# A change to a kernel

A Trainium2 kernel in Tile for eight cores. Each change is traced through the code before it is run; then its result is given, and at the end why.

## The inputs

From the reference program:

~~~python
D_MODEL = 1024
BATCH = 1
SEQ = 256
DEPTH = 1
GRID_W = 64
RET_HEADS = 4
RET_DK = 64
RET_DV = 64
NAT_HEADS = 4
NAT_DIM = 64
NAT_KH = 8
NAT_KW = 16
HGRN_HEADS = 4
HGRN_DK = 64
HGRN_DV = 64
DIFF_HEADS = 4
DIFF_DQK = 64
DIFF_DV = 128
N_BRANCH = 4
CHUNK = 64
Q_BLOCK = 128
N_EXPERTS = 64
TOP_K = 8
N_GROUPS = 8
TOPK_GROUPS = 4
EXPERT_HIDDEN = 256
SHARED_HIDDEN = 256
ROUTED_SCALE = 2.5
MOE_BLOCK = 128
EPS = 1e-5
MASK_VALUE = -1e30
ALPHA = (2.0 * DEPTH) ** 0.25
BETA = (8.0 * DEPTH) ** -0.25
RET_QK = RET_HEADS * RET_DK
RET_V = RET_HEADS * RET_DV
NAT_W = NAT_HEADS * NAT_DIM
HGRN_K = HGRN_HEADS * HGRN_DK
HGRN_V = HGRN_HEADS * HGRN_DV
DIFF_QK = DIFF_HEADS * 2 * DIFF_DQK
DIFF_V = DIFF_HEADS * DIFF_DV
SPLITS = (RET_QK, RET_QK, RET_V, RET_V,
          NAT_W, NAT_W, NAT_W,
          HGRN_K, HGRN_K, HGRN_K, HGRN_V, HGRN_V,
          DIFF_QK, DIFF_QK, DIFF_V)
IN_WIDTH = sum(SPLITS)
kernel_name = 'hybrid_gated_encoder_block'
def setup_float32(seed: int = 0) -> dict:
    key = jax.random.key(0)
    ks = iter(jax.random.split(key, 32))
    nrm = lambda shape, scale: scale * jax.random.normal(next(ks), shape, jnp.float32)
    L, D = DEPTH, D_MODEL
    return {
        'x': nrm((BATCH, SEQ, D), 1.0),
        'ln_in_g': 1.0 + nrm((D,), 0.02),
        'ln_in_b': nrm((D,), 0.02),
        'w_in': nrm((L, D, IN_WIDTH), D ** -0.5),
        'w_gate': nrm((L, D, N_BRANCH * D), D ** -0.5),
        'b_gate': nrm((L, N_BRANCH * D), 0.1),
        'w_br_ret': nrm((L, RET_V, D), RET_V ** -0.5),
        'w_br_nat': nrm((L, NAT_W, D), NAT_W ** -0.5),
        'w_br_hgrn': nrm((L, HGRN_V, D), HGRN_V ** -0.5),
        'w_br_diff': nrm((L, DIFF_V, D), DIFF_V ** -0.5),
        'w_out': nrm((L, D, D), BETA * D ** -0.5),
        'ret_gn': 1.0 + nrm((L, RET_HEADS, RET_DV), 0.02),
        'nat_rpb': nrm((L, NAT_HEADS, 2 * NAT_KH - 1, 2 * NAT_KW - 1), 0.1),
        'hgrn_lb': nrm((L, 2, HGRN_K), 1.0),
        'hgrn_gn': 1.0 + nrm((L, HGRN_HEADS, HGRN_DV), 0.02),
        'diff_lambda': nrm((L, 4, DIFF_DQK), 0.1),
        'diff_subln': 1.0 + nrm((L, DIFF_HEADS, DIFF_DV), 0.02),
        'ln1_g': 1.0 + nrm((L, D), 0.02),
        'ln1_b': nrm((L, D), 0.02),
        'w_router': nrm((L, D, N_EXPERTS), D ** -0.5),
        'router_bias': nrm((L, N_EXPERTS), 0.01),
        'w_e_gate': nrm((L, N_EXPERTS, D, EXPERT_HIDDEN), D ** -0.5),
        'w_e_up': nrm((L, N_EXPERTS, D, EXPERT_HIDDEN), D ** -0.5),
        'w_e_down': nrm((L, N_EXPERTS, EXPERT_HIDDEN, D), BETA * EXPERT_HIDDEN ** -0.5),
        'w_s_gate': nrm((L, D, SHARED_HIDDEN), D ** -0.5),
        'w_s_up': nrm((L, D, SHARED_HIDDEN), D ** -0.5),
        'w_s_down': nrm((L, SHARED_HIDDEN, D), BETA * SHARED_HIDDEN ** -0.5),
        'ln2_g': 1.0 + nrm((L, D), 0.02),
        'ln2_b': nrm((L, D), 0.02),
    }
def setup_float32(seed=0):
    import zlib
    import numpy as np
    out = dict(_drawn_inputs(seed))
    spreads = {}
    factors = {'ret_gn': 3.95,
     'nat_rpb': 3.574,
     'hgrn_gn': 4.619,
     'diff_subln': 3.894,
     'ln2_g': 3.112,
     'ln2_b': 2.739}
    for name, (base, spread) in spreads.items():
        noise = np.random.default_rng([zlib.crc32(name.encode()), seed]).standard_normal(out[name].shape)
        drawn = base * np.exp(spread * noise) if base else spread * noise
        out[name] = jnp.asarray(drawn.astype(out[name].dtype))
    for name, factor in factors.items():
        out[name] = (out[name] * factor).astype(out[name].dtype)
    return out
def setup_inputs():
    return {k: jnp.asarray(v).astype(jnp.bfloat16) for k, v in setup_float32(0).items()}
~~~

## The kernel

This version passes the check below. Parts that the changes do not touch are left out, as marked.

~~~python
import math
from contextlib import ExitStack
import concourse.bass as bass
from concourse import mybir
BF = mybir.dt.bfloat16
F32 = mybir.dt.float32
F16 = mybir.dt.float16
I32 = mybir.dt.int32
U16 = mybir.dt.uint16
AF = mybir.ActivationFunctionType
OP = mybir.AluOpType
AXX = mybir.AxisListType.X
G8 = [list(range(8))]
AX = ("core_a", "core_b", "hbm")
EPS = 1e-5
ALPHA = 2.0 ** 0.25
SL = 64
NB = 256 // SL - 1
NL = 6
SLOTS = [(0, 1024, 64), (256, 1280, 64), (2048, 3072, 128), (2304, 3136, 128), (768, 3584, 128),
         (2816, 3648, 128), (512, 1536, 64), (2560, 4096, 128), (1792, 4160, 128)]
def input_shard_spec():
    e = (None, AX, None, None)
    return {
        "w_e_gate": e, "w_e_up": e, "w_e_down": e,
        "w_br_ret": (None, None, AX), "w_br_nat": (None, None, AX),
        "w_br_hgrn": (None, None, AX), "w_br_diff": (None, None, AX),
        "w_out": (None, AX, None),
        "w_s_gate": (None, None, AX), "w_s_up": (None, None, AX), "w_s_down": (None, AX, None),
    }
def kernel(tc, ins, outs):
    with ExitStack() as st:
        _body(st, tc, ins, outs)
def _body(st, tc, ins, outs):
    nc = tc.nc
    V, A, PE, PL, SP = nc.vector, nc.scalar, nc.tensor, nc.gpsimd, nc.sync
    cp = st.enter_context(tc.sbuf_pool(name="cp", bufs=1))
    wk = st.enter_context(tc.sbuf_pool(name="wk", bufs=2))
    ps = st.enter_context(tc.psum_pool(name="ps", bufs=8))
    def T(shape, dt, name, tag=None):
        return cp.tile(shape, dt, name=name, tag=tag or name)
    def PS(name, dt=F32):
        return ps.tile([128, 512 if dt == F32 else 1024], dt, name=name, tag="ps")
    A.preload_act_table_set("natural_log_exp_and_others")
    pid = nc.partition_id()
    h = pid % 4
    isb = pid // 4
    jj = T([128, 64], I32, "jj")
    ii = T([128, 64], I32, "ii")
    PL.iota(jj[:], [[0, 64]], base=0, channel_multiplier=1)
    PL.iota(ii[:].rearrange("p (a b) -> p a b", a=2), [[0, 2], [1, 32]], base=0, channel_multiplier=0)
    cji = T([128, 64], I32, "cji")
    PL.iota(cji[:], [[1, 64]], base=0, channel_multiplier=0)
    id16 = T([128, 128], F16, "id16")
    idb = T([128, 128], BF, "idb")
    warm = T([128, 256], F16, "warm")
    for i, v in enumerate((id16, idb)):
        V.memset(v[:], 0.0)
        tc.keep_in_program_order(PL.affine_select(out=v[:], in_=v[:], pattern=[[1, 128]], compare_op=OP.not_equal, fill=1.0, base=0, channel_multiplier=-1))
    V.memset(warm[:], 0.0)
    x_sb = T([128, 2, 1024], BF, "x_sb", "pm")
    for t in range(2):
        SP.dma_start(out=x_sb[:, t, :], in_=ins["x"][0, t * 128:(t + 1) * 128, :])
    rows = T([64, 128], BF, "rows")
    V.memset(rows[32:64, :], 0.0)
    A.dma_start(out=rows[0:8, :], in_=ins["ln_in_g"][:].rearrange("(k p) -> k p", p=128))
    A.dma_start(out=rows[8:16, :], in_=ins["ln_in_b"][:].rearrange("(k p) -> k p", p=128))
    xo = T([128, 256], BF, "xo")
    for t in range(2):
        A.dma_start(out=xo[t * 64:(t + 1) * 64, :], in_=ins["x"][0, bass.ds(pid * 16 + t * 128, 16), :].rearrange("pp (q j) -> q pp j", q=4))
    wall = T([128, 8, 6144], BF, "wall")
    weg = lambda e: wall[:, e, 0:2048].rearrange("p (k n) -> p k n", k=8)
    weu = lambda e: wall[:, e, 2048:4096].rearrange("p (k n) -> p k n", k=8)
    wed = lambda e: wall[:, e, 4096:6144].rearrange("p (k n) -> p k n", k=2)
    chain = []
    def bulk(out, in_, depth=4):
        d = SP.dma_start(out=out, in_=in_)
        if len(chain) >= depth:
            tc.add_manual_dep(d.ins, chain[-depth].ins.name,
                              mybir.DependencyInfo(mybir.DependencyClass.Sync, mybir.DependencyReason.DATA),
                              reason="limit the transfers in flight")
        chain.append(d)
# ... lines 83 to 105 left out
    bulk(wo[:], ins["w_out"][0])
    wr = T([128, 8, 64], BF, "wr")
    bulk(wr[:], ins["w_router"][0].rearrange("(k p) n -> p k n", p=128))
    wsg = T([128, 8, 2, 32], BF, "wsg")
    bulk(wsg[:, :, 0, :], ins["w_s_gate"][0].rearrange("(k p) n -> p k n", p=128))
    bulk(wsg[:, :, 1, :], ins["w_s_up"][0].rearrange("(k p) n -> p k n", p=128))
    wsd = T([32, 1024], BF, "wsd")
    bulk(wsd[:], ins["w_s_down"][0])
    def load_expert(e):
        for hf in range(2):
            ks = slice(hf * 4, hf * 4 + 4)
            bulk(weg(e)[:, ks, :], ins["w_e_gate"][0, e].rearrange("(k p) n -> p k n", p=128)[:, ks, :])
            bulk(weu(e)[:, ks, :], ins["w_e_up"][0, e].rearrange("(k p) n -> p k n", p=128)[:, ks, :])
        for hf in range(2):
            bulk(wed(e)[:, hf, :], ins["w_e_down"][0, e].rearrange("(k p) n -> p k n", p=128)[:, hf, :])
# ... lines 121 to 142 left out
    hc = T([128, 3], F32, "hc")
    V.tensor_copy(hc[:].unsqueeze(1), hc4[:, bass.ds(h, 1), :])
    scr = wall[:, 5, :].bitcast(F32)
    dist = scr[:, 0:512].bitcast(I32)
# ... lines 147 to 179 left out
    V.memset(wps[0][:, 0:1], 0.0)
    def keep_warm(n, rhs=None):
        w = wps[0]
        rhs = warm[:] if rhs is None else rhs
        for i in range(n):
            tc.keep_in_program_order(PE.matmul(w[:, 0:256], lhsT=warm[:, 0:128], rhs=rhs, start=True, stop=True))
    thr = T([128, NL - 1], F32, "thr")
    for lv in range(1, NL):
# ... lines 188 to 202 left out
    for t in range(2):
# ... lines 204 to 207 left out
        A.activation(rstd[:, t:t + 1], lnv[:, t:t + 1], AF.Exp, scale=-0.5)
        V.tensor_scalar(xn[:, t, :], x_sb[:, t, :], mv[:, t, 0:1], rstd[:, t:t + 1], op0=OP.subtract, op1=OP.mult)
    cols = T([128, 64], F32, "cols")
    hT = T([128, 8, 256], F16, "hT", "hT")
    where = {0: (0, 0), 1: (0, 1), 2: (0, 2), 3: (0, 3), 4: (2, 0), 5: (1, 0), 6: (1, 1), 7: (1, 2)}
    KO = (0, 5, 1, 2, 6, 3, 7, 4)
    hcol = T([128, 6], F32, "hcol")
    def head_col(i):
        colp2 = PS("colp2", BF)
        PE.transpose(colp2[:, 0:64], rows[:], idb[0:64, 0:64])
        V.tensor_copy(cols[:, 16:64], colp2[:, 16:64])
        if i == 0:
            V.tensor_scalar(hcol[:, 0:1], cols[:, bass.ds(h + 48, 1)], 0.8, None, op0=OP.mult)
        else:
            V.tensor_copy(hcol[:, 1:2], cols[:, bass.ds(h + 52, 1)])
        for b in range(4):
            PL.tensor_scalar(hcol[:, 2 + b:3 + b], cols[:, bass.ds(pid + (16 + b * 8), 1)], -1.0, None, op0=OP.mult)
# ... lines 225 to 230 left out
    def gate_mm(b, ks):
        for k in ks:
            tc.keep_in_program_order(PE.matmul(gps[b // 2][:, (b % 2) * 256:(b % 2 + 1) * 256], lhsT=wgt[:, k, b, :], rhs=hT[:, k, :],
                                               start=(k == 0), stop=(k == 7)))
    def gates(half):
        hb = slice(half * 2, half * 2 + 2)
        lg = scr[:, 2048:3072].rearrange("p (b n) -> p b n", b=4)
        for b in (half * 2, half * 2 + 1):
            A.activation(lg[:, b, :], gps[half][:, (b % 2) * 256:(b % 2 + 1) * 256], AF.Exp, bias=hcol[:, 2 + b:3 + b], scale=-1.0)
        A.activation(lg[:, hb, :], lg[:, hb, :], AF.Ln, bias=1.0)
        return A.activation(gate[:, hb, :], lg[:, hb, :], AF.Exp, scale=-1.0)
    def rms_tail(oall, g_col, out, mult, v):
        osq = wk.tile([128, 256], BF, name="osq", bufs=1)
# ... lines 244 to 246 left out
        rs = wk.tile([128, 256], F32, name="rs", bufs=1)
        if mult is not None:
            tt = wk.tile([128, 256], F32, name="tt", tag="sg2", bufs=1)
            V.scalar_tensor_tensor(tt[:], oall, g_col, mult, op0=OP.mult, op1=OP.mult)
        A.activation(rs[:], msp[:, 0:256], AF.Ln, bias=epst[:])
        A.activation(rs[:], rs[:], AF.Exp, scale=-0.5)
        if mult is None:
            V.scalar_tensor_tensor(out, oall, g_col, rs[:], op0=OP.mult, op1=OP.mult)
        else:
            V.tensor_tensor(out, tt[:], rs[:], op=OP.mult)
    def proj(out, s, n, rhs_of_k):
        for k in KO:
            PE.matmul(out, lhsT=wq[:, k, s:s + n, :].rearrange("p s n -> p (s n)"), rhs=rhs_of_k(k), start=(k == KO[0]), stop=(k == KO[-1]))
    bsel = T([128, 128], F32, "bsel")
    def own_stats(z, after=None):
        s6 = wk.tile([128, 6], F32, name="s6")
        bn = V.bn_stats(s6[:], z)
        if after is not None:
            tc.add_manual_dep(bn.ins, after.ins.name, mybir.DependencyInfo(mybir.DependencyClass.Sync, mybir.DependencyReason.DATA),
                              reason="not ahead of the arms")
        m2 = wk.tile([128, 2], F32, name="m2")
        V.bn_aggr(m2[:], s6[:])
        V.scalar_tensor_tensor(m2[:, 1:2], m2[:, 0:1], m2[:, 0:1], m2[:, 1:2], op0=OP.mult, op1=OP.add)
        return m2
    def own_norm(z, m2, g, b, outs_, warm=0):
        sp = PS("stp")
        tc.keep_in_program_order(PE.matmul(sp[:, 0:2], lhsT=bsel[:], rhs=m2[:], start=True, stop=True))
        keep_warm(warm)
        m3 = wk.tile([128, 2], F32, name="m3")
        V.tensor_copy(m3[:], sp[:, 0:2])
        rs1 = wk.tile([128, 1], F32, name="rs1")
        V.scalar_tensor_tensor(rs1[:], m3[:, 0:1], m3[:, 0:1], m3[:, 1:2], op0=OP.mult, op1=OP.subtract)
        zn = wk.tile([128, 256], F32, name="zn", tag="PQ6", bufs=1)
        A.activation(rs1[:], rs1[:], AF.Ln, bias=epst[:], scale=-1.0)
        V.scalar_tensor_tensor(zn[:], z, m3[:, 0:1], g, op0=OP.subtract, op1=OP.mult)
        A.activation(rs1[:], rs1[:], AF.Exp, scale=-0.5)
        for o in outs_:
            V.scalar_tensor_tensor(o, zn[:], rs1[:], b, op0=OP.mult, op1=OP.add)
        return zn, rs1
    def split16(v, hl):
        V.tensor_copy(hl[0][:], v[:])
        V.tensor_tensor(hl[1][:], v[:], hl[0][:], op=OP.subtract)
    ah = T([128, 256], F32, "ah")
    ahl = [T([128, 256], F16, "ah_hi"), T([128, 256], F16, "ah_lo")]
    def own_in():
        b0 = V.tensor_scalar(bsi[:, 128:129], bsi[:, 128:129], 79, None, op0=OP.bitwise_and)
        bsf = T([128, 129], F32, "bsf")
        V.tensor_copy(bsf[:], bsi[:])
        V.tensor_scalar(bsel[:], bsf[:, 0:128], bsf[:, 128:129], 0.25, op0=OP.is_equal, op1=OP.mult)
        tc.add_manual_dep(b0.ins, after.ins.name, mybir.DependencyInfo(mybir.DependencyClass.Sync, mybir.DependencyReason.DATA),
                          reason="not ahead of the arms")
        return own_stats(xo[:], after)
    def own_in2():
        own_norm(xo[:], own_m2, vecs[:, 0, :], vecs[:, 1, :], [ah[:]], warm=18)
        V.tensor_scalar(ah[:], ah[:], ALPHA, None, op0=OP.mult)
        split16(ah, ahl)
    S32 = T([128, 2, 2, 32], F16, "S32")
    S128 = T([128, 2, 2, 128], F16, "S128")
    SX = T([128, 2, 128], F16, "SX")
# ... lines 306 to 311 left out
    def front(n):
        keep_warm(n)
        colp = PS("colp", BF)
        PE.transpose(colp[:, 0:16], rows[0:16, :], idb[0:16, 0:16])
        V.tensor_copy(cols[:, 0:16], colp[:, 0:16])
        tps = [PS("tpv", F16), PS("tpa", F16), PS("tpw", F16)]
        for t in range(2):
            for k in KO:
                i, c = where[k]
                c0 = c * 256 + t * 128
                PE.transpose(tps[i][:, c0:c0 + 128], xn[:, t, k * 128:(k + 1) * 128], id16[:])
            keep_warm(6 if t == 0 else 4)
        for k in KO:
            i, c = where[k]
            i = tps[i][:, c * 256:c * 256 + 256]
            if k < 5:
                pin(V.tensor_scalar(hT[:, k, :], i, cols[:, k:k + 1], cols[:, 8 + k:9 + k], op0=OP.mult, op1=OP.add))
            else:
                pin(A.activation(hT[:, k, :], i, AF.Identity, bias=cols[:, 8 + k:9 + k], scale=cols[:, k:k + 1]))
        qp = [PS("qp0"), PS("qp1")]
        proj(qp[0][:, 0:256], 2, 2, fwd)
        proj(qp[1][:, 0:256], 4, 2, fwd)
        return qp
    pin = tc.keep_in_program_order
    with tc.If(pid < 4) as arm:
        qp = front(14)
        gt = wk.tile([128, 64], F32, name="gt", bufs=1)
        pin(V.tensor_tensor(gt[:], ii[:], jl[:], op=OP.is_gt))
        xf = wk.tile([128, 64], F32, name="xf", bufs=1)
        V.tensor_copy(xf[:], xr[:])
        V.tensor_tensor(xf[:], xf[:], gt[:], op=OP.mult)
        lm = wk.tile([128, NL, 64], U16, name="lm", bufs=1)
        V.tensor_scalar(lm[:, 0, :], xr[:], 0.0, None, op0=OP.is_equal)
        V.tensor_tensor(lm[:, 1:NL, :], xf[:].unsqueeze(1).to_broadcast([128, NL - 1, 64]),
                        thr[:].unsqueeze(2).to_broadcast([128, NL - 1, 64]), op=OP.is_ge)
        fp = PS("fp")
        proj(fp[0:64, 0:256], 8, 1, fwd)
        proj(fp[64:128, 0:256], 8, 1, rev)
        dm = wall[:, 6, 4096:5120].bitcast(F32)
        ad = scr[:, 512:1024]
        pin(A.activation(ad, dd, AF.Abs, scale=hc[:, 1:2]))
        V.scalar_tensor_tensor(dm, dd, hc[:, 0:1], ad, op0=OP.mult, op1=OP.subtract)
        fe = scr[:, 2048:2816]
        pin(A.activation(fe[0:64, 0:256], qp[0][0:64, 0:256], AF.Exp, scale=-1.0))
        pin(A.activation(fe[64:128, 0:256], _reap(qp[0][64:128, 255:256], [qp[0][64:128, 0:1].ap[0], [-1, 256]]), AF.Exp, scale=-1.0))
        pin(A.activation(fe[:, 256:512], qp[1][:, 0:256], AF.Exp, scale=-1.0))
        pin(A.activation(fe[:, 0:512], fe[:, 0:512], AF.Ln, bias=1.0))
        pin(A.activation(fe[:, 0:512], fe[:, 0:512], AF.Exp, scale=-1.0))
        pin(A.activation(fe[:, 512:768], fp[:, 0:256], AF.Exp, scale=-1.0))
        pin(A.activation(fe[:, 512:768], fe[:, 512:768], AF.Ln, bias=1.0))
        pin(A.activation(fe[:, 512:768], fe[:, 512:768], AF.Exp, scale=-1.0))
        pin(A.activation(dm, dm, AF.Exp, bias=ln8[:]))
        PL.affine_select(out=dm.rearrange("p (a b) -> p a b", a=2), in_=dm.rearrange("p (a b) -> p a b", a=2), pattern=[[-128, 2], [1, 256]],
                         compare_op=OP.not_equal, fill=0.25, base=0, channel_multiplier=-1)
        uu, sg = fe[:, 0:256], fe[:, 256:512]
        q0 = wk.tile([128, 256], F16, name="q0", bufs=1)
        PQ = [wk.tile([128, 2, 256], F16, name=f"PQ{i}", tag=f"PQ{i}", bufs=1) for i in range(8)]
        QL, PR = [p[:, 0, :] for p in PQ], [p[:, 1, :] for p in PQ]
        V.tensor_scalar(QL[0], uu, -1.0, 1.0, op0=OP.mult, op1=OP.add)
        V.tensor_tensor(q0[:], fp[:, 0:256], fe[:, 512:768], op=OP.mult)
        V.tensor_tensor(PR[0], q0[:], uu, op=OP.mult)
# ... lines 373 to 386 left out
        def small_level(lv, K, Q):
            for d in range(2):
                lp = PS(f"lp{d}")
                ln = slice(64 * d, 64 * d + 64)
                for t in range(2):
                    for b in range(4):
                        c0 = t * 128 + b * 32
                        PE.matmul(lp[32 * b:32 * b + 32, t * 32:(t + 1) * 32], lhsT=K[ln, c0:c0 + 32], rhs=Q[ln, c0:c0 + 32],
                                  start=True, stop=True, skip_group_check=True)
                pend.append((d, lv, lp))
        def take(todo):
            for d, lv, lp in todo:
                V.copy_predicated(S32[:, d].rearrange("p t i -> p (t i)"), lm[:, lv, :], lp[:, 0:64])
# ... lines 400 to 404 left out
        for lv in range(8):
            B = 1 << lv
            K, Q = QL[lv], PR[lv]
# ... lines 408 to 411 left out
            elif lv == 5:
                for d in range(2):
# ... lines 414 to 420 left out
                    for m in range(2):
                        (A.copy if d == 0 else V.tensor_copy)(S128[64 * m:64 * m + 32, d, :, 64 * m + 32:64 * m + 64],
                                                              lp[64 * m:64 * m + 32, 0:64].rearrange("p (t i) -> p t i", t=2))
            elif lv == 6:
                for d in range(2):
                    lp = PS(f"lp{d}")
                    ln = slice(64 * d, 64 * d + 64)
                    for t in range(2):
                        PE.matmul(lp[0:64, t * 64:(t + 1) * 64], lhsT=K[ln, t * 128:t * 128 + 64], rhs=Q[ln, t * 128 + 64:t * 128 + 128],
                                  start=True, stop=True, skip_group_check=True)
                    (A.copy if d == 0 else V.tensor_copy)(S128[0:64, d, :, 64:128], lp[0:64, 0:128].rearrange("p (t i) -> p t i", t=2))
            else:
                for d in range(2):
# ... lines 434 to 450 left out
            if lv < 6:
                nt = wk.tile([128, nb], F32, name=f"tot{lv}", bufs=1)
# ... lines 453 to 459 left out
        s16 = wk.tile([128, 512], F16, name="s16", bufs=1)
# ... lines 461 to 478 left out
    with arm.Else():
        qp = front(4)
        cpi = wk.tile([128, 1], I32, name="cpi", bufs=1)
        pin(V.tensor_copy(cpi[:], jj[:, 0:1]))
        V.tensor_scalar(cpi[:], cpi[:], 63, None, op0=OP.bitwise_and)
        cpf = wk.tile([128, 1], F32, name="cpf", bufs=1)
# ... lines 485 to 487 left out
        cjf = wk.tile([128, 64], F32, name="cjf", bufs=1)
        pin(V.tensor_copy(cjf[:], cji[:]))
        V.tensor_scalar(cjf[:], cjf[:], cpf[:], None, op0=OP.subtract)
        c1 = wk.tile([128, 64], F32, name="c1", bufs=1)
        V.tensor_scalar(c1[:], cjf[:], 0.0, None, op0=OP.is_ge)
        cm = wk.tile([128, 64], U16, name="cm", bufs=1)
        V.scalar_tensor_tensor(cm[:], cjf[:], 16.0, c1[:], op0=OP.is_lt, op1=OP.mult)
        r8 = wk.tile([128, 8, 64], BF, name="r8", tag="PQ4", bufs=1)
        pin(A.mul(r8[:], rpb[:].rearrange("p a b c -> p (a b) c"), 8.0))
        V.copy_predicated(nb8[:], cm[:].unsqueeze(1).to_broadcast([128, 8, 64]), r8[:])
        lp_ = wk.tile([128, 2, 64], F32, name="lp_", bufs=1)
        lv4 = lamb[:].rearrange("p (a b c) -> p a b c", a=2, b=2)
        pin(V.tensor_tensor(lp_[:], lv4[:, :, 0, :], lv4[:, :, 1, :], op=OP.mult))
        ls = wk.tile([128, 2], F32, name="ls", bufs=1)
        V.tensor_reduce(ls[:], lp_[:], axis=AXX, op=OP.add)
        A.activation(ls[:], ls[:], AF.Exp)
        lam = wk.tile([128, 1], F32, name="lam", bufs=1)
        V.scalar_tensor_tensor(lam[:], ls[:, 0:1], 0.2, ls[:, 1:2], op0=OP.add, op1=OP.subtract)
        dqk = wk.tile([128, 2, 256], F16, name="dqk", bufs=1)
# ... lines 507 to 533 left out
        mx = wk.tile([128, 3, 2], F32, name="mx", bufs=1)
        rsum = wk.tile([128, 3, 2], F32, name="rsum", bufs=1)
        ex = [wk.tile([128, 2, 256], F16, name=f"ex{m}", tag=f"PQ{m}", bufs=1) for m in range(3)]
        for m in range(3):
            V.tensor_reduce(mx[:, m, :], sc[m][:].rearrange("p (a b) -> p a b", a=2), axis=AXX, op=OP.max)
            V.tensor_scalar(mx[:, m, :], mx[:, m, :], -0.125, None, op0=OP.mult)
            for t in range(2):
                A.activation(ex[m][:, t, :], sc[m][:, t * 256:(t + 1) * 256], AF.Exp, bias=mx[:, m, t:t + 1], scale=0.125,
                             accum_out=rsum[:, m, t:t + 1])
            V.reciprocal(rsum[:, m, :], rsum[:, m, :])
        V.tensor_scalar(rsum[:, 1, :], rsum[:, 1, :], lam[:], None, op0=OP.mult)
        pT = wall[:, 6, 5120:6144].bitcast(F16).rearrange("p (a b c) -> p a b c", a=2, b=2)
        for w, m in enumerate((0, 2)):
            tpp = PS("tpp", F16)
            for t in range(2):
                if m == 0:
                    V.tensor_scalar(ex[1][:, t, :], ex[1][:, t, :], rsum[:, 1, t:t + 1], None, op0=OP.mult)
                    V.scalar_tensor_tensor(ex[0][:, t, :], ex[0][:, t, :], rsum[:, 0, t:t + 1], ex[1][:, t, :], op0=OP.mult, op1=OP.subtract)
                else:
                    V.tensor_scalar(ex[2][:, t, :], ex[2][:, t, :], rsum[:, 2, t:t + 1], None, op0=OP.mult)
                for jt in range(2):
                    PE.transpose(tpp[:, jt * 256 + t * 128:jt * 256 + t * 128 + 128], ex[m][:, t, jt * 128:(jt + 1) * 128], id16[:])
            (V.tensor_copy if w == 0 else A.copy)(pT[:, w, :, :].rearrange("p a b -> p (a b)"), tpp[:, 0:512])
        pv = PS("pv")
        pn = PS("pn")
# ... lines 559 to 567 left out
    with tc.collective(replica_groups=G8, shared_outs=[yall[:]], sems=1) as cc:
# ... lines 569 to 571 left out
        cc.wait_inc(r0, 32, acquire=[yall[:]])
    keep_warm(26)
    after = gates(0)
    gates(1)
# ... lines 576 to 579 left out
    for t in range(2):
        ts = slice(t * 128, t * 128 + 128)
        for c in range(4):
            f, l = c == 0, c == 3
            pin(PE.matmul(mb[t][0][:, 0:128], lhsT=wA[0:64, c, :], rhs=yall[0:64, c, 0, ts], start=f, stop=l, skip_group_check=True))
            pin(PE.matmul(mb[t][1][:, 0:128], lhsT=wA[64:128, c, :], rhs=yall[64:128, c, 0, ts], start=f, stop=l, skip_group_check=True))
        for c in range(4):
            pin(PE.matmul(mb[t][0][:, 128:256], lhsT=wN[:, c, :], rhs=yall[0:64, 4 + c, 1, ts], start=(c == 0), stop=(c == 3), skip_group_check=True))
        for c in range(4):
            pin(PE.matmul(mb[t][1][:, 128:256], lhsT=wD[:, c, :], rhs=yall[:, 4 + c, 0, ts], start=(c == 0), stop=(c == 3), skip_group_check=True))
    keep_warm(6)
    m16 = T([128, 256], F16, "m16")
    def to_owners(name, evac, mid, res):
# ... lines 593 to 603 left out
        for i, v in enumerate(rs_):
            PE.matmul(sm[:, 0:256], lhsT=id16[:], rhs=v, start=(i == 0), stop=(i == len(rs_) - 1))
        return sm
    def evac_m(pm):
        tt_ = lambda *a, **k: tc.keep_in_program_order(V.tensor_tensor(*a, **k))
        for t in range(2):
            ts = slice(t * 128, t * 128 + 128)
            mg = [wk.tile([128, 2, 128], F16, name=f"mg{a}") for a in range(2)]
            for a in range(2):
                tt_(mg[a][:], mb[t][a][:, 0:256].rearrange("p (b n) -> p b n", b=2), gate[:, 2 * a:2 * a + 2, ts], op=OP.mult)
            tt_(mg[0][:], mg[0][:], mg[1][:], op=OP.add)
            tt_(m16[:, ts], mg[0][:, 0, :], mg[0][:, 1, :], op=OP.add)
            for n in range(2):
                pp = PS("pmp")
                PE.matmul(pp[:], lhsT=m16[:, ts], rhs=wo[:, n * 512:(n + 1) * 512], start=True, stop=True)
                (A.copy if (n == 0 or t == 0) else V.tensor_copy)(pm[:, t, n * 512:(n + 1) * 512], pp[:])
    sm = to_owners("1", evac_m, own_in2, ahl)
    h16 = T([128, 256], F16, "h16")
    h1 = T([128, 256], F32, "h1")
    zn1, rs1 = own_norm(sm[:, 0:256], own_stats(sm[:, 0:256]), vecs[:, 2, :], vecs[:, 3, :], [h16[:]])
    iom = T([128, NB + 1, SL], F16, "iom")
    PL.tensor_copy(iom[:], ioi[:])
    htm = T([128, 2, 1024], F16, "htm", "yall")
    with tc.collective(replica_groups=G8, shared_outs=[htm[:]], sems=1) as cc:
        (r,) = cc.sems
        cc.remote_dma_broadcast_einops(htm[:], h16[:], remote_sem=r, repeat="R (t q pp) j -> S (R pp) t (q j)", sizes=dict(t=2, q=4, pp=16))
        cc.wait_inc(r, 16, acquire=[htm[:]])
    top_ = PS("to", F16)
    for jh in range(2):
        PE.transpose(top_[:, jh * 128:(jh + 1) * 128], h16[:, jh * 128:(jh + 1) * 128], id16[:])
    hTo = T([128, 2, 4, 32], F16, "hTo")
    for t in range(2):
        V.tensor_copy(hTo[:, :, :, t * 16:(t + 1) * 16],
                      top_[:, 0:256].rearrange("p (jh t q pp) -> p t jh q pp", jh=2, t=2, q=4)[:, t])
    lgp = PS("lgp")
    for k in range(8):
        PE.matmul(lgp[0:32, 0:64], lhsT=hTo[:, k % 2, k // 2, :], rhs=wr[:, k, :], start=(k == 0), stop=(k == 7))
    keep_warm(16)
    sc_ = T([32, 64], F32, "sc_")
    A.activation(sc_[:], lgp[0:32, 0:64], AF.Exp, scale=-1.0)
    A.activation(sc_[:], sc_[:], AF.Ln, bias=1.0)
    A.activation(sc_[:], sc_[:], AF.Exp, scale=-1.0)
    tc.keep_in_program_order(A.preload_act_table_set("silu_and_others"))
    bi = T([32, 64], F32, "bi")
    V.tensor_tensor(bi[:], sc_[:], rbb[0:32, :], op=OP.add)
    gs = T([32, 8], F32, "gs")
    hi, lo = bi[:].rearrange("p (g e) -> p g e", g=8), None
    for w in (4, 2, 1):
        h2 = T([32, 8, w], F32, f"h2{w}")
        l2 = T([32, 8, w], F32, f"l2{w}")
        V.tensor_tensor(h2[:], hi[:, :, 0:w], hi[:, :, w:2 * w], op=OP.max)
        V.tensor_tensor(l2[:], hi[:, :, 0:w], hi[:, :, w:2 * w], op=OP.min)
        if lo is not None:
            s2 = T([32, 8, w], F32, f"s2{w}")
            V.tensor_tensor(s2[:], lo[:, :, 0:w], lo[:, :, w:2 * w], op=OP.max)
            V.tensor_tensor(l2[:], l2[:], s2[:], op=OP.max)
        hi, lo = h2[:], l2[:]
    V.tensor_tensor(gs[:].unsqueeze(2), hi, lo, op=OP.add)
    pen = T([32, 8], F32, "pen")
    gm8 = T([32, 8], F32, "gm8")
    mk_ = T([32, 64], F32, "mk_")
    t8 = T([32, 8], F32, "t8")
    ws = T([32, 1], F32, "ws")
    V.max(gm8[:], gs[:])
    V.tensor_scalar(pen[:], gs[:], gm8[:, 3:4], -1e30, op0=OP.is_lt, op1=OP.mult)
    V.tensor_tensor(bi[:].rearrange("p (g e) -> p g e", g=8), bi[:].rearrange("p (g e) -> p g e", g=8),
                    pen[:].unsqueeze(2).to_broadcast([32, 8, 8]), op=OP.add)
    V.max(t8[:], bi[:])
    V.scalar_tensor_tensor(mk_[:], bi[:], t8[:, 7:8], sc_[:], op0=OP.is_ge, op1=OP.mult, accum_out=ws[:])
    V.tensor_scalar(ws[:], ws[:], 1e-20, None, op0=OP.add)
    V.reciprocal(ws[:], ws[:])
    cwo = T([32, 64], F16, "cwo")
    tc.keep_in_program_order(V.tensor_scalar(cwo[:], mk_[:], ws[:], 2.5, op0=OP.mult, op1=OP.mult))
    cl16 = T([128, 2, 8], F16, "cl16")
    with tc.collective(replica_groups=G8, shared_outs=[cl16[:]], sems=1) as cc:
        (r,) = cc.sems
        cc.remote_dma_broadcast_einops(cl16[:], cwo[:], remote_sem=r, rearrange="R (t pp) (S e) -> S (R pp) t e", sizes=dict(t=2, e=8))
        cc.wait_inc(r, 16, acquire=[cl16[:]])
    pin(V.scalar_tensor_tensor(h1[:], zn1[:], rs1[:], vecs[:, 3, :], op0=OP.mult, op1=OP.add))
    V.tensor_scalar(h1[:], h1[:], ALPHA, None, op0=OP.mult)
    h1l = [T([128, 256], F16, "h1_hi"), T([128, 256], F16, "h1_lo")]
    split16(h1, h1l)
    hTb = T([128, 8, 256], F16, "hTb")
    for e in range(2):
        tq = PS("tq", F16)
        for k in range(4):
            for t in range(2):
                kk = k * 2 + e
                PE.transpose(tq[:, k * 256 + t * 128:k * 256 + t * 128 + 128], htm[:, t, kk * 128:(kk + 1) * 128], id16[:])
        for c in range(2):
            A.copy(hTb[:].rearrange("p (c k e) n -> p e c k n", e=2, c=2)[:, e, c], tq[:, c * 512:(c + 1) * 512].rearrange("p (k n) -> p k n", k=2))
    hk = lambda k: hTb[:, k, :]
    D = [[PS(f"D{t}{n}") for n in range(2)] for t in range(2)]
    sgp = PS("gps")
    for u in range(2):
        for k in range(8):
            PE.matmul(sgp[0:32, u * 256:(u + 1) * 256], lhsT=wsg[:, k, u, :], rhs=hk(k), start=(k == 0), stop=(k == 7))
    keep_warm(10)
    ssl = wk.tile([32, 256], F16, name="ssl", bufs=1)
    A.activation(ssl[:], sgp[0:32, 0:256], AF.Silu)
    shid = wk.tile([32, 256], F16, name="shid", bufs=1)
    pin(V.tensor_tensor(shid[:], sgp[0:32, 256:512], ssl[:], op=OP.mult))
    def shared_down():
        for t in range(2):
            for n in range(2):
                PE.matmul(D[t][n][:], lhsT=shid[:, t * 128:(t + 1) * 128], rhs=wsd[:, n * 512:(n + 1) * 512],
                          start=True, stop=False, skip_group_check=True)
    msk = T([128, 2, 8], F16, "msk")
    V.tensor_scalar(msk[:], cl16[:], 0.0, None, op0=OP.is_gt)
    pp_ = PS("pp_")
    pin(PE.matmul(pp_[:, 0:8], lhsT=tri[:], rhs=msk[:, 0, :], start=True, stop=True, skip_group_check=True))
    PE.matmul(pp_[:, 8:16], lhsT=one16[:], rhs=msk[:, 0, :], start=True, stop=False, skip_group_check=True)
    PE.matmul(pp_[:, 8:16], lhsT=tri[:], rhs=msk[:, 1, :], start=False, stop=True, skip_group_check=True)
    PE.matmul(pp_[:, 16:24], lhsT=one16[:], rhs=msk[:, 0, :], start=True, stop=False, skip_group_check=True)
    PE.matmul(pp_[:, 16:24], lhsT=one16[:], rhs=msk[:, 1, :], start=False, stop=True, skip_group_check=True)
    pos = T([128, 2, 8], F16, "pos")
    V.scalar_tensor_tensor(pos[:].rearrange("p t e -> p (t e)"), msk[:].rearrange("p t e -> p (t e)"), -1000.0, pp_[:, 0:16], op0=OP.mult, op1=OP.add)
    P = T([128, 2, 8, SL], F16, "P")
    for hf in range(2):
        es = slice(4 * hf, 4 * hf + 4)
        for t in range(2):
            V.tensor_tensor(P[:, t, es, :], iom[:, 0, :].unsqueeze(1).to_broadcast([128, 4, SL]),
                            pos[:, t, es].unsqueeze(2).to_broadcast([128, 4, SL]), op=OP.is_equal)
    cnt = T([1, 8 * NB], F32, "cnt")
    top = T([1, 8], F32, "top")
    flg = T([1, 4], F32, "flg")
    idx = T([1, 8], mybir.dt.uint32, "idx")
    flgi = T([1, 4], I32, "flgi")
    cnti = T([1, 8 * NB], I32, "cnti")
    def counts():
        V.tensor_copy(cnt[:, 0:8], pp_[0:1, 16:24])
        V.max(top[:], cnt[:, 0:8])
        V.max_index(out=idx[:], in_max=top[:], in_values=cnt[:, 0:8])
        V.tensor_scalar(flg[:, 0:1], idx[:, 0:1], 1.0, None, op0=OP.mult)
        V.scalar_tensor_tensor(flg[:, 1:2], top[:, 0:1], float(-SL), top[:, 1:2], op0=OP.add, op1=OP.max)
        V.tensor_copy(flgi[:, 0:2], flg[:, 0:2])
        for i in range(NB - 1, 0, -1):
            V.tensor_scalar(cnt[:, 8 * i:8 * i + 8], cnt[:, 0:8], float(-SL * (i + 1)), None, op0=OP.add)
        V.tensor_scalar(flg[:, 2:3], flg[:, 0:1], -1000.0, None, op0=OP.add)
        V.tensor_scalar(cnt[:, 0:8], cnt[:, 0:8], float(-SL), None, op0=OP.add)
        oh = T([1, 8], F32, "oh")
        V.tensor_scalar(oh[:], iom[0:1, 0, 0:8], flg[:, 2:3], -1000.0, op0=OP.is_equal, op1=OP.mult)
        V.tensor_tensor(cnt[:, 0:8], cnt[:, 0:8], oh[:], op=OP.add)
        V.tensor_scalar(cnt[:], cnt[:], 0.0, None, op0=OP.max)
        V.tensor_copy(cnti[:], cnt[:])
    xg = T([128, 2, 8, 4 * SL], F16, "xg")
    wsl = T([128, 4], F32, "wsl")
    PT = T([128, 4, 2, 128], F16, "PT")
    def gather(hf):
        for k2 in range(4):
            gp_ = PS("gps")
            for kk in range(2):
                k = k2 * 2 + kk
                for t in range(2):
                    PE.matmul(gp_[:, kk * 4 * SL:(kk + 1) * 4 * SL], lhsT=htm[:, t, k * 128:(k + 1) * 128],
                              rhs=P[:, t, 4 * hf:4 * hf + 4, :].rearrange("p e s -> p (e s)"), start=(t == 0), stop=(t == 1))
            (A.copy if k2 % 2 == 0 else V.tensor_copy)(xg[:, hf, 2 * k2:2 * k2 + 2, :].rearrange("p k n -> p (k n)"), gp_[:, 0:8 * SL])
    def slots_back():
        wp = PS("wp")
# ... lines 763 to 770 left out
        for p in range(4):
            for t in range(2):
                PE.transpose(tp2[0:2 * SL, (p * 2 + t) * 128:(p * 2 + t + 1) * 128], P[:, t, 2 * p:2 * p + 2, :].rearrange("p e s -> p (e s)"), id16[:])
        A.copy(PT[0:2 * SL].rearrange("p a b c -> p (a b c)"), tp2[0:2 * SL, :])
    hids, ys = {}, {}
    def gate_up(p):
        gu = PS("gu")
        for u, w in enumerate((weg, weu)):
            for i in range(2):
                e = 2 * p + i
                for ht in range(2):
                    c0 = u * 4 * SL + i * 2 * SL + ht * SL
                    for k in range(8):
                        PE.matmul(gu[:, c0:c0 + SL], lhsT=w(e)[:, k, ht * 128:(ht + 1) * 128], rhs=xg[:, p // 2, k, (e % 4) * SL:(e % 4) * SL + SL],
                                  start=(k == 0), stop=(k == 7))
        sl = wk.tile([128, 4 * SL], F32, name="sl", tag=f"PQ{p % 2}", bufs=1)
        A.activation(sl[:], gu[:, 0:4 * SL], AF.Silu)
        hids[p] = wk.tile([128, 2, 2, SL], F16, name="hid", tag=f"PQ{2 + p % 2}", bufs=1)
        V.tensor_tensor(hids[p][:].rearrange("p a b c -> p (a b c)"), gu[:, 4 * SL:8 * SL], sl[:], op=OP.mult)
    def down(p):
        ys[p] = wk.tile([128, 1024], F16, name="y", tag=f"y{p % 2}", bufs=1)
        for n in range(2):
            yp = PS("yp")
            for ht in range(2):
                for i in range(2):
                    PE.matmul(yp[SL * i:SL * i + SL, :], lhsT=hids[p][:, i, ht, :], rhs=wed(2 * p + i)[:, ht, n * 512:(n + 1) * 512],
                              start=(ht == 0), stop=(ht == 1), skip_group_check=True)
            if n == 0:
                V.tensor_scalar(ys[p][0:2 * SL, 0:512], yp[0:2 * SL, :], wsl[0:2 * SL, p:p + 1], None, op0=OP.mult)
            else:
                A.activation(ys[p][0:2 * SL, 512:1024], yp[0:2 * SL, :], AF.Copy, scale=wsl[0:2 * SL, p:p + 1])
    def scatter(p, last):
        for t in range(2):
            for n in range(2):
                PE.matmul(D[t][n][:], lhsT=PT[0:2 * SL, p, t, :], rhs=ys[p][0:2 * SL, n * 512:(n + 1) * 512], start=False, stop=last, skip_group_check=True)
    def extra_steps(e, blk, wt=None):
        X = {}
        W = lambda a, b: wall[:, bass.ds(e, 1), a:b].rearrange("p a n -> p (a n)") if wt is None else wt[a // 2048][:, a % 2048:a % 2048 + b - a]
        def w1(shape, dt, name):
            return wk.tile(shape, dt, name=name, bufs=1)
        def pick():
            P2 = X["P2"] = w1([128, 2, SL], F16, "P2")
            io = iom[:, bass.ds(blk, 1), :].rearrange("p a s -> p (a s)")
            V.tensor_tensor(P2[:], io.unsqueeze(1).to_broadcast([128, 2, SL]), pos[:, :, bass.ds(e, 1)].to_broadcast([128, 2, SL]), op=OP.is_equal)
            X["c2"] = w1([128, 2], F16, "c2")
            V.tensor_copy(X["c2"][:].unsqueeze(2), cl16[:, :, bass.ds(e, 1)])
        def fetch():
            P2 = X["P2"]
            gx = PS("gps")
            for k in range(8):
                for t in range(2):
                    PE.matmul(gx[:, k * SL:(k + 1) * SL], lhsT=htm[:, t, k * 128:(k + 1) * 128], rhs=P2[:, t, :], start=(t == 0), stop=(t == 1))
            X["xg"] = w1([128, 8, SL], F16, "xg2")
            V.tensor_copy(X["xg"][:].rearrange("p a b -> p (a b)"), gx[:, 0:8 * SL])
            tp3 = PS("tp3", F16)
            for t in range(2):
                PE.transpose(tp3[0:SL, t * 128:(t + 1) * 128], P2[:, t, :], id16[:])
            X["PT"] = w1([SL, 256], F16, "PT2")
            A.copy(X["PT"][:], tp3[0:SL, 0:256])
            wp2 = PS("wp2")
            for t in range(2):
                PE.matmul(wp2[0:SL, 0:1], lhsT=P2[:, t, :], rhs=X["c2"][:, t:t + 1], start=(t == 0), stop=(t == 1))
            X["ws"] = w1([SL, 1], F32, "ws2")
            V.tensor_copy(X["ws"][:], wp2[0:SL, 0:1])
        def gu():
            g_ = PS("gu")
            for u in range(2):
                for ht in range(2):
                    c0 = u * 2 * SL + ht * SL
                    for k in range(8):
                        o0 = u * 2048 + k * 256 + ht * 128
                        PE.matmul(g_[:, c0:c0 + SL], lhsT=W(o0, o0 + 128), rhs=X["xg"][:, k, :],
                                  start=(k == 0), stop=(k == 7))
            sl = w1([128, 2 * SL], F32, "sl2")
            A.activation(sl[:], g_[:, 0:2 * SL], AF.Silu)
            X["hid"] = w1([128, 2, SL], F16, "hid2")
            V.tensor_tensor(X["hid"][:].rearrange("p a b -> p (a b)"), g_[:, 2 * SL:4 * SL], sl[:], op=OP.mult)
        def dn():
            y2 = X["y"] = w1([SL, 1024], F16, "y2")
            for n in range(2):
                yp = PS("yp")
                for ht in range(2):
                    o0 = 4096 + ht * 1024 + n * 512
                    PE.matmul(yp[0:SL, :], lhsT=X["hid"][:, ht, :], rhs=W(o0, o0 + 512),
                              start=(ht == 0), stop=(ht == 1))
                if n == 0:
                    V.tensor_scalar(y2[:, 0:512], yp[0:SL, :], X["ws"][:], None, op0=OP.mult)
                else:
                    A.activation(y2[:, 512:1024], yp[0:SL, :], AF.Copy, scale=X["ws"][:])
        def back():
            for t in range(2):
                for n in range(2):
                    PE.matmul(D[t][n][:], lhsT=X["PT"][:, t * 128:(t + 1) * 128], rhs=X["y"][:, n * 512:(n + 1) * 512], start=False, stop=False, skip_group_check=True)
        return pick, fetch, gu, dn, back
    gather(0)
    gather(1)
# ... lines 867 to 870 left out
    for tag, n in (("hT", "w_e_gate"), ("hTb", "w_e_up"), ("pm", "w_e_down")):
        wx.append(T([128, 2048], BF, "wx_" + tag, tag))
        bulk(wx[-1][:].rearrange("p (k n) -> p k n", n=1024 if tag == "pm" else 256),
             ins[n][0, bass.ds(e1, 1)].rearrange("o (k p) n -> p (o k) n", p=128))
    pick, fetch, gu1, dn1, back1 = extra_steps(e1, 1, wx)
    gate_up(0)
    shared_down()
    slots_back()
    pick()
    gate_up(1)
    down(0)
    fetch()
    scatter(0, False)
    down(1)
    gate_up(2)
    scatter(1, False)
    down(2)
    gate_up(3)
    scatter(2, False)
    gu1()
    down(3)
    dn1()
    back1()
    with tc.If(left > SL):
        with tc.For_i(0, 8 * NB) as u:
            cu = nc.values_load(cnti[0:1, bass.ds(u, 1)], min_val=0, max_val=256)
            with tc.If(cu > 0):
                for f in extra_steps(u % 8, u // 8 + 1):
                    f()
    scatter(3, True)
    def evac_f(pm):
        for t in range(2):
            for n in range(2):
                (V.tensor_copy if n == 0 else A.copy)(pm[:, t, n * 512:(n + 1) * 512], D[t][n][:])
        tc.keep_in_program_order(A.preload_act_table_set("natural_log_exp_and_others"))
    def keep_warm2():
        wps[0] = PS("w1")
        keep_warm(14)
    sm2 = to_owners("2", evac_f, keep_warm2, h1l)
    ov = T([128, 256], BF, "ov")
    own_norm(sm2[:, 0:256], own_stats(sm2[:, 0:256]), vecs[:, 4, :], vecs[:, 5, :], [ov[:]])
    oa = T([128, 2, 1024], BF, "oa", "hT")
    with tc.collective(replica_groups=G8, shared_outs=[oa[:]], sems=1) as cc:
        (r,) = cc.sems
        cc.remote_dma_broadcast_einops(oa[:], ov[:], remote_sem=r, repeat="R (t q pp) j -> S (R pp) t (q j)", sizes=dict(t=2, q=4, pp=16))
        cc.wait_inc(r, 16, acquire=[oa[:]])
    SP.dma_start(out=outs[0][0].rearrange("(t p) d -> p t d", p=128), in_=oa[:])
def _reap(ap, dims):
    return bass.AP(tensor=ap.tensor, offset=ap.offset, ap=[list(d) for d in dims], runtime_checks=ap.runtime_checks)
~~~

## The check

Each version is built for the chip and then run in the instruction-level simulator with its race detector on. The run must end, and the outputs must be finite and agree with the reference within bounds. A version can fail by a data race, a semaphore race, a deadlock, NaN or inf, wrong values, a read of memory that it has not written, or a refusal by the build. The simulator fills memory that was never written with NaN and refuses most reads of bytes that still belong to an earlier tile. Tile gives a tile its slot at its first write; tiles of one tag take their slots in the order in which the code first writes them, while other ready work may be reordered; a deadlock over slots is found when the kernel is built. The race detector takes semaphore waits and drains, with what follows from them, as order. Queue order serves between TensorE's matmuls and transposes, except in the row-tile case below; on another engine it does not order a compute instruction's write after an earlier compute instruction's read, whatever the distance. It also counts as data races, when nothing orders them, two engines on one PSUM bank and 32-partition quadrant, reads included; two matmuls from different row tiles of one tiling mode into one bank and quadrant; and two Pool instructions in which different Q7 cores both read or both write the same 16 partitions, the cores being counted from each operand's start partition. A wait on an engine's compute instruction covers its earlier compute instructions. Most reads of SBUF or PSUM bytes last written under another tensor's name are refused, padding included.

## Change 1, to the kernel above

~~~diff
--- before.py
+++ after.py
@@ -58,6 +58,7 @@
         V.memset(v[:], 0.0)
         tc.keep_in_program_order(PL.affine_select(out=v[:], in_=v[:], pattern=[[1, 128]], compare_op=OP.not_equal, fill=1.0, base=0, channel_multiplier=-1))
     V.memset(warm[:], 0.0)
+    pin = tc.keep_in_program_order
     x_sb = T([128, 2, 1024], BF, "x_sb", "pm")
     for t in range(2):
         SP.dma_start(out=x_sb[:, t, :], in_=ins["x"][0, t * 128:(t + 1) * 128, :])
@@ -272,13 +273,11 @@
         sp = PS("stp")
         tc.keep_in_program_order(PE.matmul(sp[:, 0:2], lhsT=bsel[:], rhs=m2[:], start=True, stop=True))
         keep_warm(warm)
-        m3 = wk.tile([128, 2], F32, name="m3")
-        V.tensor_copy(m3[:], sp[:, 0:2])
         rs1 = wk.tile([128, 1], F32, name="rs1")
-        V.scalar_tensor_tensor(rs1[:], m3[:, 0:1], m3[:, 0:1], m3[:, 1:2], op0=OP.mult, op1=OP.subtract)
+        pin(V.scalar_tensor_tensor(rs1[:], sp[:, 0:1], sp[:, 0:1], sp[:, 1:2], op0=OP.mult, op1=OP.subtract))
         zn = wk.tile([128, 256], F32, name="zn", tag="PQ6", bufs=1)
         A.activation(rs1[:], rs1[:], AF.Ln, bias=epst[:], scale=-1.0)
-        V.scalar_tensor_tensor(zn[:], z, m3[:, 0:1], g, op0=OP.subtract, op1=OP.mult)
+        pin(V.scalar_tensor_tensor(zn[:], z, sp[:, 0:1], g, op0=OP.subtract, op1=OP.mult))
         A.activation(rs1[:], rs1[:], AF.Exp, scale=-0.5)
         for o in outs_:
             V.scalar_tensor_tensor(o, zn[:], rs1[:], b, op0=OP.mult, op1=OP.add)
@@ -332,7 +331,6 @@
         proj(qp[0][:, 0:256], 2, 2, fwd)
         proj(qp[1][:, 0:256], 4, 2, fwd)
         return qp
-    pin = tc.keep_in_program_order
     with tc.If(pid < 4) as arm:
         qp = front(14)
         gt = wk.tile([128, 64], F32, name="gt", bufs=1)
@@ -628,17 +626,19 @@
         (r,) = cc.sems
         cc.remote_dma_broadcast_einops(htm[:], h16[:], remote_sem=r, repeat="R (t q pp) j -> S (R pp) t (q j)", sizes=dict(t=2, q=4, pp=16))
         cc.wait_inc(r, 16, acquire=[htm[:]])
+    keep_warm(9)
     top_ = PS("to", F16)
     for jh in range(2):
-        PE.transpose(top_[:, jh * 128:(jh + 1) * 128], h16[:, jh * 128:(jh + 1) * 128], id16[:])
+        pin(PE.transpose(top_[:, jh * 128:(jh + 1) * 128], h16[:, jh * 128:(jh + 1) * 128], id16[:]))
+    keep_warm(3)
     hTo = T([128, 2, 4, 32], F16, "hTo")
     for t in range(2):
         V.tensor_copy(hTo[:, :, :, t * 16:(t + 1) * 16],
                       top_[:, 0:256].rearrange("p (jh t q pp) -> p t jh q pp", jh=2, t=2, q=4)[:, t])
     lgp = PS("lgp")
     for k in range(8):
-        PE.matmul(lgp[0:32, 0:64], lhsT=hTo[:, k % 2, k // 2, :], rhs=wr[:, k, :], start=(k == 0), stop=(k == 7))
-    keep_warm(16)
+        pin(PE.matmul(lgp[0:32, 0:64], lhsT=hTo[:, k % 2, k // 2, :], rhs=wr[:, k, :], start=(k == 0), stop=(k == 7)))
+    keep_warm(13)
     sc_ = T([32, 64], F32, "sc_")
     A.activation(sc_[:], lgp[0:32, 0:64], AF.Exp, scale=-1.0)
     A.activation(sc_[:], sc_[:], AF.Ln, bias=1.0)
@@ -646,19 +646,11 @@
     tc.keep_in_program_order(A.preload_act_table_set("silu_and_others"))
     bi = T([32, 64], F32, "bi")
     V.tensor_tensor(bi[:], sc_[:], rbb[0:32, :], op=OP.add)
+    g8 = T([32, 8, 8], F32, "g8")
+    for g in range(8):
+        V.max(g8[:, g, :], bi[:, g * 8:(g + 1) * 8])
     gs = T([32, 8], F32, "gs")
-    hi, lo = bi[:].rearrange("p (g e) -> p g e", g=8), None
-    for w in (4, 2, 1):
-        h2 = T([32, 8, w], F32, f"h2{w}")
-        l2 = T([32, 8, w], F32, f"l2{w}")
-        V.tensor_tensor(h2[:], hi[:, :, 0:w], hi[:, :, w:2 * w], op=OP.max)
-        V.tensor_tensor(l2[:], hi[:, :, 0:w], hi[:, :, w:2 * w], op=OP.min)
-        if lo is not None:
-            s2 = T([32, 8, w], F32, f"s2{w}")
-            V.tensor_tensor(s2[:], lo[:, :, 0:w], lo[:, :, w:2 * w], op=OP.max)
-            V.tensor_tensor(l2[:], l2[:], s2[:], op=OP.max)
-        hi, lo = h2[:], l2[:]
-    V.tensor_tensor(gs[:].unsqueeze(2), hi, lo, op=OP.add)
+    V.tensor_tensor(gs[:], g8[:, :, 0], g8[:, :, 1], op=OP.add)
     pen = T([32, 8], F32, "pen")
     gm8 = T([32, 8], F32, "gm8")
     mk_ = T([32, 64], F32, "mk_")
@@ -671,9 +663,8 @@
     V.max(t8[:], bi[:])
     V.scalar_tensor_tensor(mk_[:], bi[:], t8[:, 7:8], sc_[:], op0=OP.is_ge, op1=OP.mult, accum_out=ws[:])
     V.tensor_scalar(ws[:], ws[:], 1e-20, None, op0=OP.add)
-    V.reciprocal(ws[:], ws[:])
     cwo = T([32, 64], F16, "cwo")
-    tc.keep_in_program_order(V.tensor_scalar(cwo[:], mk_[:], ws[:], 2.5, op0=OP.mult, op1=OP.mult))
+    tc.keep_in_program_order(V.tensor_scalar(cwo[:], mk_[:], 2.5, ws[:], op0=OP.mult, op1=OP.divide))
     cl16 = T([128, 2, 8], F16, "cl16")
     with tc.collective(replica_groups=G8, shared_outs=[cl16[:]], sems=1) as cc:
         (r,) = cc.sems
@@ -693,16 +684,14 @@
         for c in range(2):
             A.copy(hTb[:].rearrange("p (c k e) n -> p e c k n", e=2, c=2)[:, e, c], tq[:, c * 512:(c + 1) * 512].rearrange("p (k n) -> p k n", k=2))
     hk = lambda k: hTb[:, k, :]
-    D = [[PS(f"D{t}{n}") for n in range(2)] for t in range(2)]
     sgp = PS("gps")
-    for u in range(2):
-        for k in range(8):
-            PE.matmul(sgp[0:32, u * 256:(u + 1) * 256], lhsT=wsg[:, k, u, :], rhs=hk(k), start=(k == 0), stop=(k == 7))
-    keep_warm(10)
+    for k in (0, 2, 4, 6, 1, 3, 5, 7):
+        pin(PE.matmul(sgp[0:64, 0:256], lhsT=wsg[:, k, :, :].rearrange("p u n -> p (u n)"), rhs=hk(k), start=(k == 0), stop=(k == 7)))
     ssl = wk.tile([32, 256], F16, name="ssl", bufs=1)
     A.activation(ssl[:], sgp[0:32, 0:256], AF.Silu)
     shid = wk.tile([32, 256], F16, name="shid", bufs=1)
-    pin(V.tensor_tensor(shid[:], sgp[0:32, 256:512], ssl[:], op=OP.mult))
+    pin(V.tensor_tensor(shid[:], sgp[32:64, 0:256], ssl[:], op=OP.mult))
+    D = [[PS(f"D{t}{n}") for n in range(2)] for t in range(2)]
     def shared_down():
         for t in range(2):
             for n in range(2):
@@ -885,18 +874,18 @@
     gate_up(2)
     scatter(1, False)
     down(2)
+    gu1()
     gate_up(3)
     scatter(2, False)
-    gu1()
-    down(3)
     dn1()
-    back1()
     with tc.If(left > SL):
         with tc.For_i(0, 8 * NB) as u:
             cu = nc.values_load(cnti[0:1, bass.ds(u, 1)], min_val=0, max_val=256)
             with tc.If(cu > 0):
                 for f in extra_steps(u % 8, u // 8 + 1):
                     f()
+    down(3)
+    back1()
     scatter(3, True)
     def evac_f(pm):
         for t in range(2):
~~~

### Trace

1. The diff, in order.
 a. `pin = tc.keep_in_program_order` moves to the top of `_body`; it is only a name.
 b. `own_norm`: `m3` (SBUF) goes. `rs1` and `zn` read `sp` (PSUM, tag "ps") directly, with pins.
 c. Router: `keep_warm(9)`, `keep_warm(3)` and `keep_warm(13)` instead of 16; transposes into `top_` and matmuls into `lgp` are pinned.
 d. Group score: new `g8` [32,8,8] F32 and eight `V.max`; the h2/l2/s2 tree goes.
 e. `cwo`: `V.reciprocal` goes, `op1=OP.divide` by `ws` comes in.
 f. Shared expert: one group of 64 rows in `sgp[0:64, 0:256]`, k order 0,2,4,6,1,3,5,7; `keep_warm(10)` goes; the `D` tile() calls move below `shid`.
 g. Tail: `gu1()` goes ahead of `gate_up(3)`; `down(3)` and `back1()` move below the `If(left > SL)` block.

2. Hunk a. Does any use come before the name? `own_norm` and `front` use `pin` only when called, and the new definition follows `V.memset(warm[:], 0.0)`, ahead of both. Closed.

3. Hunk b, operands. The old code copied `sp[:, 0:2]` to `m3`. The new line is `V.scalar_tensor_tensor(rs1[:], sp[:, 0:1], sp[:, 0:1], sp[:, 1:2], ...)`. The first and last inputs are tensors, and both lie in PSUM; the middle one is a pointer scalar. The Trainium skill (PSUM) states that a VectorE instruction may take at most one tensor input from PSUM, and that with two the second is read as zeros with no error; pointer scalars do not count. On the chip rs1 would become mean² − 0, and `AF.Ln` with scale −1 would take eps − mean², which is negative wherever |mean| exceeds about 0.003: a NaN. This is a real fault by the chip's rule. The printed lines do not show whether the build refuses it, or whether the simulator models the zeros. It stays open until the ranking.

4. Hunk b, second line. `V.scalar_tensor_tensor(zn[:], z, sp[:, 0:1], g, ...)`: `z` is `xo` (SBUF) or `sm`/`sm2` (PSUM), `sp` is a pointer scalar, and `g` is an SBUF slice of `vecs`. At most one tensor input is in PSUM. `sp` has one writer, the matmul with `bsel`, before both reads. Its slot is now held until `zn`, while `keep_warm` writes `wps[0]`, another tile. Legal.

5. Hunk c. `keep_warm(n)` writes `wps[0][:, 0:256]` with start and stop true, and reads `warm`, which the memset fills. `wps[0]` is not replaced until `keep_warm2`. The pinned transposes read `h16`, written by the first `own_norm` call after `to_owners`; the pinned `lgp` matmuls read `hTo`, whose two copies come before them in program order. A pin order equal to program order makes no cycle here.

6. Hunk d. For g=0 `V.max` reads `bi[:, 0:8]`, for g=3 `bi[:, 24:32]`, for g=7 `bi[:, 56:64]`; each writes 8 values in `g8[:, g, :]`. `V.max(t8[:], bi[:])` followed by the use of `t8[:, 7:8]` as the eighth value shows that the output is sorted from the largest. So `g8[:, :, 0] + g8[:, :, 1]` is the sum of the two largest, as the tree gave. All 64 columns of `g8` are written before the read. Same numbers.

7. Hunk e. `mk_ * 2.5 / ws` against `mk_ * (1/ws) * 2.5`: equal apart from rounding. `ws` is [32,1] F32 and written by `accum_out` and then the add of 1e-20, so it is not zero. The VectorE page names a DIVIDE ALU operation. No fault found.

8. Hunk f. `wsg[:, k, :, :]` is two runs of 32 that lie next to each other, so "p u n -> p (u n)" is 64 contiguous columns; the output is rows 0 to 63, gate in 0:32 and up in 32:64. First trip k=0 has start, last trip k=7 has stop, a middle trip such as k=6 neither: one group, eight terms. `hTb` chunk kk = 2k+e is complete for even kk after e=0, so the order fits. `shid` takes `sgp[32:64, 0:256]` from PSUM and `ssl` from SBUF partitions 0:32. The hang model of the Trainium skill (VectorE) concerns two SBUF inputs in different quadrants; here there is one SBUF input. The first write of `D` is still in `shared_down`, so moving the tile() calls does not move its slots.

9. Hunk g, `gu1` first. `gu1` reads `X["xg"]` from `fetch()`, which is issued after `down(0)`. It writes `sl2` and `hid2`; `gate_up(3)` uses PQ1 and PQ3, whose earlier users `gate_up(1)` and `down(1)` are already issued. `dn1` reads `hid2` and `ws2`, both written. Fine so far.

10. Hunk g, `down(3)` after the loop. It reads `hids[3]` (PQ3) and writes tag y1, whose earlier tile is last read by `scatter(1, False)`. The loop body uses neither PQ3 nor y1. Closed.

11. Hunk g, `back1` after the loop. It reads `X["PT"][:, t*128:(t+1)*128]` and `X["y"]`. These come from `w1([SL, 256], F16, "PT2")` and `w1([SL, 1024], F16, "y2")`, and `w1` is `wk.tile(shape, dt, name=name, bufs=1)`: one slot each, named only by `name`. Question: does anything take these slots again between `dn1()` and `back1()`? The loop body runs `extra_steps(u % 8, u // 8 + 1)` and calls all five functions, so `fetch` asks for a new "PT2" and `dn` a new "y2" from the same pool. The body is built once, whatever `cnti` holds at run time, so the demand exists even when no trip has cu > 0.

12. Slot count for "PT2": slots 1. Tile one is first written by `A.copy(X["PT"][:], tp3...)` in the straight-line `fetch()`, and is released only after its last accessor, now `back1`. Tile two is first written inside the `If`, so that write waits for `back1`. "y2" has the same shape: tile one is written by `dn1`, read by `back1`, and tile two is written by the loop's `dn`.

13. Can the scheduler issue `back1` ahead of the block and so free the slots? `back1` writes `D[t][n]` with `start=False`, and the loop's own `back` writes the same four `D` tiles earlier in the program. The write-after-write dependency puts `back1` after the block. The block is scheduled as one unit and cannot admit `back1` inside. Hence block waits for the "PT2" slot, the slot for `back1`, and `back1` for the block: a cycle. Before the change `back1()` stood ahead of the `If`, and the other straight-line tiles (P2, c2, xg2, ws2, sl2, hid2) still have their last reads ahead of it, so only PT2 and y2 are caught.

14. Left-out lines: `slots_back` and `to_owners` are partly unseen, as is the computation of `left`; none of them writes "PT2" or "y2" in the printed part, and the cycle does not need them.

15. Ranking. Two faults stand. The slot cycle of steps 11 to 13 follows on every schedule and is met during the build. The two PSUM tensor inputs of step 3 break a chip rule that is described as raising no error, so its effect would show only at run time, unless the build checks it; if it does so when the instruction is made, a refusal would come first. The forecast is a deadlock over the slots of "PT2" and "y2", with the PSUM operands as the main alternative.

Verdict before the run: it deadlocks (chance of passing: 4 in 100).

### Result

The version deadlocked.

~~~text
concourse.bass_interp.DeadlockException: Deadlock detected!
Tile PT2_1909 (needed by I-1855, BassTileConditionalBlock from kernel.py::881) is waiting for a slot of tag 'PT2' (without tag= or offset=, a tile's tag is its name) of pool 'wk' (bufs=1); all of that tag's slots are held by PT2_1626.
If the tiles on a line above must be live at the same time, raise bufs= for their tag or give some of them another tag.
~~~

## Trying a fix

Steps 11 to 13 found it: PT2_1626 is the tile of the straight-line `fetch()`, held for the moved `back1()`; PT2_1909 is the loop's, wanted by block I-1855. `back1()` must precede the block, which frees `y2` too. Step 3's second PSUM tensor input is also mended.

~~~diff
--- before.py
+++ after.py
@@ -275,5 +275,7 @@
         keep_warm(warm)
         rs1 = wk.tile([128, 1], F32, name="rs1")
-        pin(V.scalar_tensor_tensor(rs1[:], sp[:, 0:1], sp[:, 0:1], sp[:, 1:2], op0=OP.mult, op1=OP.subtract))
+        m3 = wk.tile([128, 1], F32, name="m3")
+        V.tensor_copy(m3[:], sp[:, 1:2])
+        pin(V.scalar_tensor_tensor(rs1[:], sp[:, 0:1], sp[:, 0:1], m3[:], op0=OP.mult, op1=OP.subtract))
         zn = wk.tile([128, 256], F32, name="zn", tag="PQ6", bufs=1)
         A.activation(rs1[:], rs1[:], AF.Ln, bias=epst[:], scale=-1.0)
@@ -879,4 +881,5 @@
     scatter(2, False)
     dn1()
+    back1()
     with tc.If(left > SL):
         with tc.For_i(0, 8 * NB) as u:
@@ -886,5 +889,4 @@
                     f()
     down(3)
-    back1()
     scatter(3, True)
     def evac_f(pm):
~~~

With `back1()` ahead of the `If`, every tile of the straight-line `extra_steps` has its last read before the block, so no slot waits on it. `down(3)` stays behind the loop and shares no single-buffer tag with it; the four `D` tiles leave four PSUM slots. The `m3` copy leaves one PSUM tensor input per instruction. Remaining risks are the new divide and the `sgp` read at partition 32, which the deadlock kept from running. Chance of passing: 86 in 100.

The patched version stopped with an error in the simulator.

~~~text
concourse.bass_interp.WorkerFailure: Worker process crashed during simulation: 1 (exit code 1), 2 (exit code 1), 3 (exit code 1), 4 (exit code 1), 5 (exit code 1), 6 (exit code 1), 7 (exit code 1), 8 (exit code 1)
Worker 1 raised NotImplementedError: DVE TensorScalarPtr wait:S[DVE_88]>=142 out=[dt.float16@cwo_1254_set:[[64, 32], [1, 64]]] in=[dt.float32@mk__1245_set:[[64, 32], [1, 64]], 2.5, dt.float32@ws_1247_set:[[1, 32], [1, 1]]] op0=AluOpType.mult reverse0=False op1=AluOpType.divide reverse1=False apply_transpose=False is_tensor_scalar_addr=False is_scalar_tensor_tensor=False is_tensor_tensor_scan=False negate_second_output=False  update:S[DVE_88]++1 layer=timed_kernel: divide has no VectorE implementation on trn2 (neuron-cc rejects it); use GpSimd
(The other workers' errors are in this exception's `raised`, and on stderr.)
~~~

### A second try, on top of the first

The deadlock over `PT2` is gone: the version now builds and reaches simulation. A fault that it hid shows. The instruction in the message writes `cwo` [32, 64] from `mk_`, the immediate 2.5 and the pointer scalar `ws` [32, 1], with `op0` mult and `op1` divide. This is hunk e, which dropped `V.reciprocal(ws[:], ws[:])` and divided instead. VectorE has no divide on trn2, so step 7's reading of a DIVIDE operation in the VectorE page as leave for this line was wrong. The repair must supply 1/ws by an operation that the engine has, then multiply. `V.reciprocal` is already used on `rsum` and served here before the change. No other printed line uses `OP.divide`.

~~~diff
--- before.py
+++ after.py
@@ -667,5 +667,6 @@
     V.tensor_scalar(ws[:], ws[:], 1e-20, None, op0=OP.add)
     cwo = T([32, 64], F16, "cwo")
-    tc.keep_in_program_order(V.tensor_scalar(cwo[:], mk_[:], 2.5, ws[:], op0=OP.mult, op1=OP.divide))
+    V.reciprocal(ws[:], ws[:])
+    tc.keep_in_program_order(V.tensor_scalar(cwo[:], mk_[:], ws[:], 2.5, op0=OP.mult, op1=OP.mult))
     cl16 = T([128, 2, 8], F16, "cl16")
     with tc.collective(replica_groups=G8, shared_outs=[cl16[:]], sems=1) as cc:
~~~

The two lines are those of the passing kernel, so operands, dtypes and order against the collective are known good, and `ws` is at least about 1e-20 before the reciprocal. Both `own_norm` calls up to the router ran without a refusal. What remains unrun lies behind `cwo`: the 64-row `sgp` group with its read at partition 32, and the new tail order. Neither shows a fault by the code. Chance of passing: 88 in 100.

The patched version passed the check.

The run confirms both patches together. The patched version was not run on a chip. The deadlock and the divide are cured; `m3` for the second PSUM operand was never tested alone. Given up are `back1()` behind the loop, the division and part of the direct reads of `sp`.

## Why change 1 failed

A tile made without a tag takes its name as tag, so the straight-line calls and the loop's calls of `w1` share one slot per name. A later tile of such a tag can be written inside the `If` only when the earlier tile's last reader can be scheduled before the block. In the kernel before the change, `back1()` stood ahead of the `If` and gave it that place.

The second fault has a rule of its own: `OP.divide` has no VectorE implementation on trn2, so a quotient there is a reciprocal and a multiply.

On a chip. The build stops while the instructions are being ordered, so no program exists and nothing reaches a chip.

The trace in hindsight. The forecast of a deadlock was right, and by the right cause: steps 11 to 13 decided it. Step 15's order, the slot cycle ahead of the PSUM operands, held: the build got past the two-input `scalar_tensor_tensor` as far as the scheduling. What the simulator would have made of those operands is not run, since the patched version copies `sp[:, 1:2]` to `m3` and leaves one PSUM tensor input. Step 7 was wrong to find no fault in `OP.divide`: the first patched version stopped in the simulator for it, and the last returns to `V.reciprocal`. Steps 11 to 13 rested nothing on left-out lines.

To carry over. When the last reader of a straight-line tile is moved below an `If` or loop whose body writes tiles of the same tag, and that tag has `bufs=1`, check whether a dependency (here on `D`) keeps that reader behind the block. A deadlock found at the build leaves untested every open point that only a run can show.
